# A change to a kernel

A Trainium2 kernel in Tile. Each change is traced through the code before it is run; then its result is given, and at the end why.

## The inputs

From the reference program:

~~~python
D_MODEL = 1024
BATCH = 1
SEQ = 1024
DEPTH = 1
CHUNK = 64
Q_BLOCK = 128
SB_HEADS = 8
SB_HEAD_DIM = 64
SB_WIDTH = SB_HEADS * SB_HEAD_DIM
HG_HEADS = 4
HG_HEAD_DIM = 128
HG_WIDTH = HG_HEADS * HG_HEAD_DIM
N_BRANCH = 2
D_FF = 4 * D_MODEL
IN_COLS = 3 * SB_WIDTH + 4 * HG_WIDTH + N_BRANCH * D_MODEL
EPS = 1e-6
kernel_name = "hybrid_stickbreak_hgrn2_gated_merge"
_drawn_inputs = setup_inputs
def setup_inputs(seed: int = 0) -> dict:
    key = jax.random.key(seed)
    ks = jax.random.split(key, 14)
    f32 = jnp.float32
    def nrm(k, shape, fan_in):
        return jax.random.normal(k, shape, f32) * (fan_in ** -0.5)
    return {
        "x": jax.random.normal(ks[0], (BATCH, SEQ, D_MODEL), f32),
        "norm1_g": 1.0 + 0.05 * jax.random.normal(ks[1], (DEPTH, D_MODEL), f32),
        "w_in": nrm(ks[2], (DEPTH, D_MODEL, IN_COLS), D_MODEL),
        "b_gate": 0.05 * jax.random.normal(ks[3], (DEPTH, N_BRANCH * D_MODEL), f32),
        "lb_logits": 0.5 * jax.random.normal(ks[4], (DEPTH + 1, HG_WIDTH), f32),
        "hg_norm_g": 1.0 + 0.05 * jax.random.normal(ks[5], (DEPTH, HG_WIDTH), f32),
        "w_o_sb": nrm(ks[6], (DEPTH, SB_WIDTH, D_MODEL), SB_WIDTH),
        "w_o_hg": nrm(ks[7], (DEPTH, HG_WIDTH, D_MODEL), HG_WIDTH),
        "w_out": nrm(ks[8], (DEPTH, D_MODEL, D_MODEL), D_MODEL),
        "norm2_g": 1.0 + 0.05 * jax.random.normal(ks[9], (DEPTH, D_MODEL), f32),
        "w_ff1": nrm(ks[10], (DEPTH, D_MODEL, D_FF), D_MODEL),
        "w_ff2": nrm(ks[11], (DEPTH, D_FF, D_MODEL), D_FF),
        "final_g": 1.0 + 0.05 * jax.random.normal(ks[12], (D_MODEL,), f32),
    }
def setup_inputs(seed=0):
    import zlib
    import numpy as np
    out = dict(_drawn_inputs(seed))
    spreads = {}
    factors = {'b_gate': 6.422, 'lb_logits': 2.921, 'hg_norm_g': 3.533}
    for name, (base, spread) in spreads.items():
        noise = np.random.default_rng([zlib.crc32(name.encode()), seed]).standard_normal(out[name].shape)
        drawn = base * np.exp(spread * noise) if base else spread * noise
        out[name] = __import__('jax').numpy.asarray(drawn.astype(out[name].dtype))
    for name, factor in factors.items():
        out[name] = (out[name] * factor).astype(out[name].dtype)
    return out
~~~

## The kernel

This version passes the check below. Parts that the changes do not touch are left out, as marked.

~~~python
from collections import deque
from contextlib import ExitStack
import concourse.bass as bass
import concourse.tile as tile
from concourse import mybir
from concourse._compat import with_exitstack
from concourse.masks import make_identity
F32 = mybir.dt.float32
F32R = mybir.dt.float32r
I32 = mybir.dt.int32
U8 = mybir.dt.uint8
AF = mybir.ActivationFunctionType
ALU = mybir.AluOpType
AX = mybir.AxisListType
PSUM = bass.MemoryType.PSUM
NOSYNC = mybir.DependencyInfo(mybir.DependencyClass.NoSync, mybir.DependencyReason.DATA)
P = 128
T = 1024
D = 1024
NT = T // P
KT = D // P
SBW = 512
HGW = 512
NHS = 8
DHS = 64
NHG = 4
FF = 4096
NG = FF // 512
EPS = 1e-6
C_Q, C_K, C_V = 0, 512, 1024
C_F, C_I, C_QH, C_GH = 1536, 2048, 2560, 3072
C_GA, C_GB = 3584, 4608
# ... lines 33 to 50 left out
):
    nc = tc.nc
    X = x[0]
    OUT = out[0]
    W_IN, W_OSB, W_OHG, W_OUT = w_in[0], w_o_sb[0], w_o_hg[0], w_out[0]
    W_F1, W_F2 = w_ff1[0], w_ff2[0]
    N_FULL, N_HALF = 40, 10
    AHEAD = 2
    cpool = ctx.enter_context(tc.tile_pool(name="consts", bufs=1))
    small = ctx.enter_context(tc.tile_pool(name="small", bufs=2))
    spool = ctx.enter_context(tc.tile_pool(name="slots", bufs=N_FULL))
    hpool = ctx.enter_context(tc.tile_pool(name="halves", bufs=N_HALF))
    wpool = ctx.enter_context(tc.tile_pool(name="wts", bufs=2))
    psum = ctx.enter_context(tc.tile_pool(name="psum", bufs=8, space=PSUM))
    def slot(name, dt=F32):
        return spool.tile([P, 1024], dt, tag="s", name=name)
    def slot_n(name, n, dt=F32):
        if n <= 512:
            return hpool.tile([P, 512], dt, tag="h", name=name)
        return slot(name, dt)
    def bank(name):
        return psum.tile([P, 512], F32, tag="p", name=name)
    class Lane:
        def __init__(self):
            self.ends = []
            self.last = None
            self.gates = ()
    lanes = {"main": Lane(), "fill": Lane()}
    cur = ["main"]
    def after(ins, earlier):
        if earlier is not None and earlier.ins is not ins.ins:
            tc.add_manual_dep(ins.ins, earlier.ins.name, NOSYNC, reason="issue order")
        return ins
    def open_block(name):
        cur[0] = name
        lane = lanes[name]
        lane.gates = (lane.last,)
        if name == "main":
            lane.ends.append(lane.last)
        else:
            ends = lanes["main"].ends
            lane.gates += tuple(ends[-AHEAD : len(ends) - AHEAD + 1])
    def pe(ins):
        lane = lanes[cur[0]]
        for g in lane.gates:
            after(ins, g)
        lane.last = ins
        return ins
    def matmul(*a, **k):
        return pe(nc.tensor.matmul(*a, **k))
    def transpose(dst, src):
        return pe(nc.tensor.transpose(dst, src, ident))
    last_load = [None]
    def load(dst, src):
        last_load[0] = after(nc.sync.dma_start(dst, src), last_load[0])
    def hi_copy(dst, src):
        nc.scalar.copy(dst, src)
    def lo_sub(dst, src, hi):
        nc.vector.tensor_tensor(out=dst, in0=src, in1=hi.bitcast(F32), op=ALU.subtract)
    def hi_lo(h, l, src):
        hi_copy(h, src)
        lo_sub(l, src, h)
    def mul(out, a, b):
        nc.vector.tensor_tensor(out=out, in0=a, in1=b, op=ALU.mult)
    def halves():
        return ((i, slice(i * 512, (i + 1) * 512)) for i in range(2))
    ident = cpool.tile([P, P], F32, tag="ident", name="ident")
    make_identity(nc, ident)
    expo = cpool.tile([P, NT], F32, tag="expo", name="expo")
    nc.gpsimd.memset(expo, -0.5)
    xt = []
    for tb in range(4):
# ... lines 123 to 125 left out
    NPR = 44
# ... lines 127 to 135 left out
    ):
        load(prow[r0 : r0 + n, :], src.rearrange("(a b) -> a b", b=P))
        r0 += n
    pt = bank("ppar")
    pe(nc.tensor.transpose(pt[:, :NPR], prow, ident[:NPR, :NPR]))
    prm = cpool.tile([P, NPR], F32, tag="prm", name="prm")
    nc.vector.tensor_copy(prm, pt[:, :NPR])
    G1, G2, BG, LB0, LB1, HGN = 0, 8, 16, 32, 36, 40
    lb = cpool.tile([P, 4], F32, tag="lb", name="lb")
    oml = cpool.tile([P, 4], F32, tag="oml", name="oml")
    lmx = small.tile([P, 4], F32, tag="lmx", name="lmx")
    le = small.tile([P, 8], F32, tag="le", name="le")
# ... lines 148 to 157 left out
    nc.scalar.activation(le, le, AF.Exp)
    nc.vector.tensor_tensor(out=lmx, in0=le[:, 0:4], in1=le[:, 4:8], op=ALU.add)
    nc.vector.reciprocal(lmx, lmx)
    mul(lb, le[:, 0:4], lmx)
    nc.vector.tensor_scalar(
        out=oml, in0=lb, scalar1=-1.0, scalar2=1.0, op0=ALU.mult, op1=ALU.add
    )
    def inv_rms(ssq, n, inv, name):
        y = small.tile([P, n], F32, tag=f"rs_y{n}", name=f"{name}_y", bufs=4)
        nc.gpsimd.tensor_scalar(
            out=ssq, in0=ssq, scalar1=inv, scalar2=EPS, op0=ALU.mult, op1=ALU.add
        )
        nc.gpsimd.tensor_tensor(out=y, in0=ssq, in1=expo[:, :n], op=ALU.pow)
        return y
    last_evac = [None]
    def token_rstd(src, name):
        scr = slot(f"{name}_scr")
        ssq = small.tile([P, 1], F32, tag="ssq1", name=f"{name}_ss", bufs=4)
        after(nc.scalar.activation(scr, src, AF.Square, accum_out=ssq), last_evac[0])
        return inv_rms(ssq, 1, 1.0 / D, name)
    class Acts:
        def __init__(self, name):
            self.name = name
            self.t = {}
        def make(self, half, kp):
            self.t[half, kp] = (
                slot(f"{self.name}h{half}{kp}", F32R),
                slot(f"{self.name}l{half}{kp}", F32R),
            )
            return self.t[half, kp]
        def mov(self, kt, half):
            h, l = self.t[half, kt // 2]
            c = (kt % 2) * 512
            return h[:, c : c + 512], l[:, c : c + 512]
        def stat(self, kt, tb):
            h, l = self.t[tb // 4, kt // 2]
            c = (kt % 2) * 512 + (tb % 4) * P
            return h[:, c : c + P], l[:, c : c + P]
    def norm_transpose(acts, half, src, gain0, name, lane):
        for kp in range(KT // 2):
            hi, lo = acts.make(half, kp)
            for j, cs in halves():
                kt = 2 * kp + j
                pb = bank(f"{name}t{half}{kt}")
                open_block(lane)
                for b in range(4):
# ... lines 204 to 218 left out
    class Quads:
        def __init__(self):
            self.raw, self.hl, self.s1 = {}, {}, []
        @staticmethod
        def part(t, pr, n):
            return t.rearrange("p (k t) -> p k t", k=2)[:, :, pr * P : (pr + n) * P]
        def fill(self, pr, src, name):
            for kp in range(KT // 2):
                if pr == 0:
                    for q in range(2):
                        self.raw[q, kp] = slot(f"{name}q{q}{kp}")
                pb = bank(f"{name}t{pr}{kp}")
                open_block("fill")
                for q in range(2):
                    for j in range(2):
                        kt, b = 2 * kp + j, 2 * q + j
                        transpose(
                            pb[:, b * P : (b + 1) * P],
                            src[2 * pr + q][:, kt * P : (kt + 1) * P],
                        )
                for q in range(2):
                    last_evac[0] = nc.scalar.copy(
                        self.part(self.raw[q, kp], pr, 1),
                        pb[:, q * 256 : (q + 1) * 256].rearrange("p (k t) -> p k t", k=2),
                    )
        def split(self, i, kp, src, pr=0, n=4):
            if (i, kp) not in self.hl:
                self.hl[i, kp] = tuple(slot(f"sq{n_}{i}{kp}", F32R) for n_ in "hl")
            h, l = (self.part(t, pr, n) for t in self.hl[i, kp])
            hi_lo(h, l, self.part(src, pr, n))
        def plain(self, i, pr, n):
            for kp in range(2):
                self.split(i, kp, self.raw[0, kp + 2 * (i - 1)], pr, n)
        def sums(self, pr, n, first=True, then=True):
            r = self.raw
            def tt(out, a, b, op):
                nc.vector.tensor_tensor(
                    out=self.part(out, pr, n),
                    in0=self.part(a, pr, n),
                    in1=self.part(b, pr, n),
                    op=op,
                )
            for kp in range(2):
                if pr == 0 and first:
                    self.s1.append(slot(f"sq1{kp}"))
                if first:
                    tt(self.s1[kp], r[1, kp], r[1, kp + 2], ALU.add)
                    tt(r[1, kp], r[0, kp], r[1, kp], ALU.subtract)
                    tt(r[0, kp], self.s1[kp], r[0, kp], ALU.subtract)
            for kp in range(2):
                if then:
                    tt(r[0, kp + 2], r[0, kp + 2], r[0, kp], ALU.subtract)
        def sum_form(self, i):
            r = self.raw
            src = {
                6: (r[0, 0], r[0, 1]),
                5: self.s1,
                7: (r[1, 0], r[1, 1]),
                4: (r[1, 2], r[1, 3]),
                3: (r[0, 2], r[0, 3]),
            }[i]
            for kp in range(2):
                self.split(i, kp, src[kp])
        def form(self, i, k, c0=0, n=512):
            h, l = self.hl[i, k // 2]
            c = (k % 2) * 512 + c0
            return h[:, c : c + n], l[:, c : c + n]
    class Unit:
        def __init__(self, name, pieces, wide=False):
            self.name = name
            self.pieces = pieces
            self.wide = wide
            self.raw = None
            self.hl = None
        def load(self):
            if self.raw is not None:
                return
            self.raw = []
            for i, dmas in enumerate(self.pieces):
                r = wpool.tile([P, 1024], F32, tag="raw", name=f"{self.name}r{i}")
                for lo_c, n, src in dmas:
                    kt = src.shape[1]
                    dst = r.rearrange("p (k c) -> p k c", k=kt)
                    load(dst[:, :, lo_c : lo_c + n], src)
                self.raw.append(r)
        def split(self):
            if self.hl is not None:
                return
            self.load()
            self.hl = []
            for i, r in enumerate(self.raw):
                if self.wide:
                    h = slot(f"{self.name}h{i}", F32R)
                    l = slot(f"{self.name}l{i}", F32R)
                else:
                    h = wpool.tile([P, 1024], F32R, tag="whi", name=f"{self.name}h{i}")
                    l = wpool.tile([P, 1024], F32R, tag="wlo", name=f"{self.name}l{i}")
                hi_lo(h, l, r)
                self.hl.append((h, l))
    def cols_unit(name, parts):
        dmas, c = [], 0
        for mat, c0, n in parts:
            dmas.append((c, n, mat[:, c0 : c0 + n].rearrange("(k p) c -> p k c", p=P)))
            c += n
        return Unit(name, [dmas])
    class Stream:
        def __init__(self):
            self.jobs = []
            self.pos = 0
            self.gen = None
        def add(self, units, body):
            self.jobs.append((units, body))
            return len(self.jobs)
        def _start(self):
            units, body = self.jobs[self.pos]
            for u in units:
                u.split()
            if self.pos > 0:
                self.prefetch()
            self.gen = body()
        def prefetch(self):
            nxt = []
            for us, _ in self.jobs[self.pos + 1 :]:
                nxt += [u for u in us if u.hl is None]
                if len(nxt) >= 2:
                    break
            if nxt:
                nxt[0].split()
            if len(nxt) > 1:
                nxt[1].load()
        def step(self):
            if self.gen is None:
                if self.pos >= len(self.jobs):
                    return False
                self._start()
            open_block("fill")
            if next(self.gen, StopIteration) is StopIteration:
                self.gen = None
                self.pos += 1
            return True
        def advance(self, n, upto):
            for _ in range(n):
                if self.pos >= upto or not self.step():
                    return
        def finish(self, upto):
            while self.pos < upto:
                if not self.step():
                    return
    st = Stream()
    def three(ps, wh, wl, xh, xl, first, last, goes_on=False):
        matmul(ps, wh, xh, start=first, stop=False, skip_group_check=goes_on)
        matmul(ps, wh, xl, start=False, stop=False, skip_group_check=goes_on)
        matmul(ps, wl, xh, start=False, stop=last, skip_group_check=goes_on)
    def proj_half(ps, hl, mov, nk, half, wcol=lambda k: k * P):
        wh, wl = hl
        for kt in range(nk):
            c = wcol(kt)
            xh, xl = mov(kt, half)
            three(ps, wh[:, c : c + P], wl[:, c : c + P], xh, xl, kt == 0, kt == nk - 1)
            if kt % 2 == 1:
                yield
    def proj_jobs(group, acts):
        def body():
            for half in range(2):
                for name, unit, ep in group:
                    ps = bank(f"{name}_{half}")
                    yield from proj_half(ps, unit.hl[0], acts.mov, KT, half)
                    ep(ps, half)
        return st.add([u for _, u, _ in group], body)
    def token_steps(name, unit, acts, tbs, epilogue):
        for tb in tbs:
            ps = bank(f"{name}_{tb}")[:, 0:256]
            for kt in range(KT):
                sh, sl = acts.stat(kt, tb)
                wh, wl = unit.hl[kt // 4]
                cs = slice((kt % 4) * 256, (kt % 4 + 1) * 256)
                three(ps, sh, sl, wh[:, cs], wl[:, cs], kt == 0, kt == KT - 1)
                if kt == 3:
                    yield
            epilogue(ps, tb)
            yield
    def wide_unit(name, mat, c0):
        return Unit(
            name,
            [
                [
                    (
                        0,
                        256,
                        mat[k * 512 : (k + 1) * 512, c0 : c0 + 256].rearrange(
                            "(k p) c -> p k c", p=P
                        ),
                    )
                ]
                for k in range(2)
            ],
            wide=True,
        )
    xn = Acts("xn")
    def norm1_half(half):
        for b in range(4):
            t = xt[4 * half + b]
            r = token_rstd(t, f"n1_{half}{b}")
            nc.vector.tensor_scalar(out=t, in0=t, scalar1=r, scalar2=None, op0=ALU.mult)
        yield
        yield from norm_transpose(xn, half, xt, G1, "xn", "main")
    vt, qk, osb = {}, {}, {}
    def v_epilogue(quad):
        def ep(ps, tb):
            if tb % 2 == 0:
                vt[quad, tb // 2] = slot(f"V{quad}_{tb // 2}", F32R)
            V = vt[quad, tb // 2].rearrange("p (t h s d) -> p t h s d", t=2, h=4, s=2)
            src = ps.rearrange("p (h d) -> p h d", h=4)
            hi_lo(V[:, tb % 2, :, 0, :], V[:, tb % 2, :, 1, :], src)
        return ep
    def v_stat(h, tb):
        c = ((tb % 2) * 4 + h % 4) * P
        return vt[h // 4, tb // 2][:, c : c + P]
    def qk_epilogue(h):
        def ep(ps, half):
            if half == 0:
                qk[h] = tuple(slot(f"{n}{h}", F32R) for n in ("QH", "QL", "KS"))
            QH, QL, KS = qk[h]
            cs = slice(half * 512, (half + 1) * 512)
            hi_copy(KS[0:64, cs], ps[64:128])
            hi_copy(QH[0:64, cs], ps[0:64])
            lo_sub(KS[64:128, cs], ps[64:128], KS[0:64, cs])
            lo_sub(QL[0:64, cs], ps[0:64], QH[0:64, cs])
            for Q in (QH, QL):
                nc.gpsimd.dma_start(Q[64:128, cs].bitcast(F32), Q[0:64, cs].bitcast(F32))
        return ep
    def v_unit(quad):
        return wide_unit(f"wv{quad}", W_IN, C_V + quad * 256)
    def v_job(quad):
        unit = v_unit(quad)
        return st.add(
            [unit], lambda: token_steps(f"pjv{quad}", unit, xn, range(NT), v_epilogue(quad))
        )
    def qk_item(h):
        u = cols_unit(f"wqk{h}", [(W_IN, C_Q + h * DHS, DHS), (W_IN, C_K + h * DHS, DHS)])
        return f"pjqk{h}", u, qk_epilogue(h)
    def first_job():
        name, u_qk, ep = qk_item(0)
        u_v = v_unit(0)
        def body():
            for half in range(2):
                if half == 1:
                    u_v.split()
                    st.prefetch()
                ps = bank(f"{name}_{half}")
                yield from proj_half(ps, u_qk.hl[0], xn.mov, KT, half)
                ep(ps, half)
            yield from token_steps("pjv0", u_v, xn, range(NT), v_epilogue(0))
        return st.add([u_qk], body)
    j_qk = {0: first_job()}
    for h in range(1, NHS):
# ... lines 475 to 477 left out
    QB_ORDER = (7, 0, 6, 1, 5, 2, 4, 3)
# ... lines 479 to 481 left out
    def scores(h, qb):
        open_block("main")
        nk = (qb + 1) * P
        QH, QL, KS = qk[h]
        bt, rm = slot_n(f"bt{h}_{qb}", nk), slot_n(f"rm{h}_{qb}", nk)
        for s0 in range(0, nk, 512):
            m = min(nk - s0, 512)
            n = max(m, 256)
            z = bank(f"z{h}_{qb}_{s0}")
            for i, Q in enumerate((QH, QL)):
                matmul(
# ... lines 493 to 497 left out
                )
            cs = slice(s0, s0 + m)
            nc.scalar.activation(rm[:, cs], z[:, :m], AF.Sigmoid, scale=-0.125)
            nc.scalar.activation(bt[:, cs], z[:, :m], AF.Sigmoid, scale=0.125)
        for t, fill in ((rm, 1.0), (bt, 0.0)):
            lastsel[0] = nc.gpsimd.affine_select(
                out=t[:, nk - P : nk],
# ... lines 505 to 508 left out
                compare_op=ALU.is_gt,
                fill=fill,
            )
        zs[h, qb] = (bt, rm)
    def weights(h, qb):
        nk = (qb + 1) * P
        bt, rm = zs[h, qb]
        rr = rm[:, :nk][:, ::-1]
        nc.vector.tensor_tensor_scan(
            out=rr, data0=rr, data1=rr, initial=1.0, op0=ALU.mult, op1=ALU.min
        )
        mul(bt[:, : nk - 1], bt[:, : nk - 1], rm[:, 1:nk])
    def turn(h, qb):
# ... lines 522 to 525 left out
        if (h, qc) not in wTt:
            wTt[h, qc] = [
                tuple(
                    slot_n(f"wT{n}{h}_{qc}_{k0}", 256 * min(nkb - k0, 4), F32R).rearrange(
                        "p (k q) -> p k q", q=256
                    )
                    for n in "hl"
                )
                for k0 in range(0, nkb, 4)
            ]
        tiles = wTt[h, qc]
        qs = slice(par * P, (par + 1) * P)
        if par == 0:
            for t in tiles[-1]:
                after(nc.gpsimd.memset(t[:, (nkb - 1) % 4, qs].bitcast(F32), 0.0), lastsel[0])
        for i, (th, tl) in enumerate(tiles):
            n = min(qb + 1 - 4 * i, 4)
            if n <= 0:
                continue
            pw = bank(f"pw{h}_{qb}_{i}")
            for kb in range(n):
                s0 = (4 * i + kb) * P
                transpose(pw[:, kb * P : (kb + 1) * P], bt[:, s0 : s0 + P])
            hi_lo(
                th[:, 0:n, qs], tl[:, 0:n, qs], pw[:, : n * P].rearrange("p (k q) -> p k q", q=P)
            )
        seen[h, qc] = seen.get((h, qc), 0) + 1
        return (h, qc) if seen[h, qc] == 2 else None
    def values(h, qc):
        open_block("main")
        tiles = wTt.pop((h, qc))
        nkb = 2 * qc + 2
        po = bank(f"po{h}_{qc}")[:, 0:256]
        for kb in range(nkb):
            for i in range(2):
                matmul(
                    po,
                    v_stat(h, kb),
                    tiles[kb // 4][i][:, kb % 4, :],
                    start=kb == 0 and i == 0,
                    stop=kb == nkb - 1 and i == 1,
                )
        pair, r = h // 2, (h % 2) * DHS
# ... lines 569 to 573 left out
        nc.vector.tensor_tensor(
            out=osb[pair][r : r + DHS, qc * 256 : (qc + 1) * 256],
            in0=po[r : r + DHS, :],
            in1=tmp[r : r + DHS, :],
            op=ALU.add,
        )
    hg, ohg = {}, {}
    def hg_slot(h, key, half):
        if half == 0:
            hg[h, key] = slot(f"{key}{h}")
        return hg[h, key][:, half * 512 : (half + 1) * 512]
    def f_epilogue(h):
        def ep(ps, half):
# ... lines 587 to 592 left out
            nc.vector.tensor_scalar(
# ... lines 594 to 597 left out
                op0=ALU.mult,
                op1=ALU.add,
            )
        return ep
    def i_job(h):
        unit = wide_unit(f"wi{h}", W_IN, C_I + h * P)
        def ep(ps, tb):
            for j in range(2):
                if tb == 0:
                    hg[h + j, "v"] = slot(f"v{h + j}")
                nc.scalar.copy(hg[h + j, "v"][:, tb * P : (tb + 1) * P], ps[:, j * P : (j + 1) * P])
        return st.add([unit], lambda: token_steps(f"pji{h}", unit, xn, range(NT), ep))
    def silu_epilogue(h, key):
        def ep(ps, half):
            t = hg_slot(h, key, half)
            nc.scalar.activation(t, ps, AF.Sigmoid)
            mul(t, ps, t)
        return ep
    j_hg = {}
    for h in range(NHG):
# ... lines 618 to 621 left out
        ):
            if key == "g" and h % 2 == 0:
                i_job(h)
            u = cols_unit(f"w{key}{h}", [(W_IN, c0 + h * P, P)])
# ... lines 626 to 629 left out
    def make_masks():
# ... lines 631 to 634 left out
        for l in range(6):
# ... lines 636 to 638 left out
            m = cpool.tile([P, P], U8, tag=f"mask{l}", name=f"mask{l}")
# ... lines 640 to 643 left out
    def chunks(t):
        return t.rearrange("p (c t) -> p c t", t=P)
    def over_chunks(t):
        return t.unsqueeze(1).to_broadcast([P, 4, P])
    def hg_levels(h):
        dec, k, q = (hg[h, n] for n in ("pp", "k", "q"))
        sc = hg[h, "sc"] = slot(f"sc{h}")
        def scores_of(name):
            open_block("main")
            banks = []
            for half in range(2):
                S = bank(f"{name}_{half}")
                for c in range(4):
                    cs = slice((4 * half + c) * P, (4 * half + c + 1) * P)
                    matmul(S[:, c * P : (c + 1) * P], k[:, cs], q[:, cs], start=True, stop=True)
                banks.append(S)
            return banks
        banks = scores_of(f"sd{h}")
        for half, cs in halves():
            mul(q[:, cs], q[:, cs], dec[:, cs])
        for half, cs in halves():
            mul(chunks(sc[:, cs]), chunks(banks[half]), over_chunks(ident))
        yield
        for l in range(7):
            H = 1 << l
            n = 512 // (2 * H)
            if l < 6:
                banks = scores_of(f"sl{h}_{l}")
            else:
                open_block("main")
                S = bank(f"sl{h}_{l}")
                for c in range(NT):
                    matmul(
                        S[0:H, c * H : (c + 1) * H],
                        k[:, c * P : c * P + H],
                        q[:, c * P + H : (c + 1) * P],
                        start=True,
                        stop=True,
                    )
            for half, cs in halves():
# ... lines 684 to 701 left out
    def hg_tail(h):
        dec, k, q, g, v, sc = (hg.pop((h, n)) for n in ("pp", "k", "q", "g", "v", "sc"))
        fc = small.tile([P, NT], F32, tag="fc", name=f"fc{h}")
# ... lines 705 to 707 left out
        for half in range(2):
            n = 4 - half
            pk = bank(f"pk{h}_{half}")
            for c in range(n):
                cs = slice((4 * half + c) * P, (4 * half + c + 1) * P)
                transpose(pk[:, c * P : (c + 1) * P], kh[:, cs])
            nc.scalar.copy(ktk[:, half * 512 : half * 512 + n * P], pk[:, : n * P])
        yield
        open_block("main")
        for half in range(2):
            pkv = bank(f"pkv{h}_{half}")
            for j in range(4 - half):
                c = 4 * half + j
                cs, js = slice(c * P, (c + 1) * P), slice(j * P, (j + 1) * P)
                matmul(pkv[:, js], ktk[:, cs], v[:, cs], start=True, stop=True)
                dst = Ss[:, (c + 1) * P : (c + 2) * P]
                if c == 0:
                    nc.vector.tensor_copy(dst, pkv[:, js])
                else:
                    nc.vector.scalar_tensor_tensor(
# ... lines 728 to 731 left out
                        op0=ALU.mult,
                        op1=ALU.add,
                    )
        yield
        ons = []
        for half in range(2):
            open_block("main")
            po = bank(f"pho{h}_{half}")
            ssq = small.tile([P, 4], F32, tag="ssq4", name=f"hss{h}_{half}")
            sq = small.tile([P, P], F32, tag="sq", name=f"hsq{h}_{half}", bufs=1)
            for j in range(4):
                c = 4 * half + j
                cs, js = slice(c * P, (c + 1) * P), slice(j * P, (j + 1) * P)
                matmul(po[:, js], sc[:, cs], v[:, cs], start=True, stop=c == 0)
                if c:
                    matmul(po[:, js], qh[:, cs], Ss[:, cs], start=False, stop=True)
                nc.scalar.activation(sq, po[:, js], AF.Square, accum_out=ssq[:, j : j + 1])
            rstd = inv_rms(ssq, 4, 1.0 / P, f"hn{h}_{half}")
            on = slot_n(f"hon{h}_{half}", 512)
            mul(chunks(on), chunks(po), rstd.unsqueeze(2).to_broadcast([P, 4, P]))
            ons.append(on)
            yield
        for half, cs in halves():
            open_block("main")
            pot = bank(f"pot{h}_{half}")
            for j in range(4):
                js = slice(j * P, (j + 1) * P)
                transpose(pot[:, js], ons[half][:, js])
            nc.vector.scalar_tensor_tensor(
                out=g[:, cs],
                in0=pot,
                scalar=prm[:, HGN + h : HGN + h + 1],
                in1=g[:, cs],
                op0=ALU.mult,
                op1=ALU.mult,
            )
            yield
        ohg[h] = g
    class Split:
        def __init__(self, name):
            self.name = name
            self.t = {}
        def put(self, i, src):
            h, l = slot(f"{self.name}h{i}", F32R), slot(f"{self.name}l{i}", F32R)
            hi_lo(h, l, src)
            self.t[i] = (h, l)
        def mov(self, kt, half):
            h, l = self.t[kt]
            s = slice(half * 512, (half + 1) * 512)
            return h[:, s], l[:, s]
    a_sb, a_hg = Split("asb"), Split("ahg")
    mg, gate = {}, {}
    mgs = Acts("ms")
    def merged_split(half, kp):
        hi, lo = mgs.make(half, kp)
        for j, cs in halves():
            hi_lo(hi[:, cs], lo[:, cs], mg[2 * kp + j][:, half * 512 : (half + 1) * 512])
    def gate_epilogue(which, cb):
        def ep(ps, half):
            if half == 0:
                gate[which, cb] = slot(f"g{which}{cb}")
            b = prm[:, BG + which * KT + cb : BG + which * KT + cb + 1]
            dst = gate[which, cb][:, half * 512 : (half + 1) * 512]
            nc.scalar.activation(dst, ps, AF.Sigmoid, bias=b)
        return ep
    def out_job(which, cp):
        mat = (W_OSB, W_OHG)[which]
        src = mat[:, cp * 256 : (cp + 1) * 256].rearrange("(k p) c -> p k c", p=P)
        unit = Unit(f"wo{which}{cp}", [[(0, 256, src)]])
        acts = (a_sb, a_hg)[which]
        def body():
            if which == 1 and cp == 3:
                for kp in range(3):
                    merged_split(1, kp)
            for half, cs in halves():
                for j in range(2):
                    cb = 2 * cp + j
                    ps = bank(f"py{which}{cb}_{half}")
                    yield from proj_half(
                        ps, unit.hl[0], acts.mov, 4, half, lambda k: k * 256 + j * P
                    )
                    g = gate[which, cb][:, cs]
                    if which == 0:
                        if half == 0:
                            mg[cb] = slot(f"mg{cb}")
                        mul(mg[cb][:, cs], ps, g)
                    else:
                        mul(g, ps, g)
                        nc.vector.tensor_tensor(
                            out=mg[cb][:, cs], in0=mg[cb][:, cs], in1=g, op=ALU.add
                        )
                if which == 1 and (half == 0 or cp == 3):
                    merged_split(half, cp)
        return st.add([unit], body)
    j_out = {}
    for which in range(2):
        for cp in range(4):
            for cb in (2 * cp, 2 * cp + 1):
                c0 = (C_GA, C_GB)[which] + cb * P
                u = cols_unit(f"wg{which}{cb}", [(W_IN, c0, P)])
                proj_jobs([(f"pjg{which}{cb}", u, gate_epilogue(which, cb))], xn)
            j_out[which, cp] = out_job(which, cp)
    hres = []
    scratch = ctx.enter_context(
        tc.tile_pool(name="scratch", bufs=1, space=bass.MemoryType.DRAM)
    )
    def dram(name, shape):
        return scratch.tile(shape, F32, tag=name, name=name)
    hn = Quads()
    hsrc, hd = {}, {}
    g2b = [None]
    def norm2_token(tb):
        r = token_rstd(hres[tb], f"n2_{tb}")
        yield
        hsrc[tb] = slot(f"hn{tb}")
        nc.vector.scalar_tensor_tensor(
            out=hsrc[tb], in0=hres[tb], scalar=r, in1=g2b[0], op0=ALU.mult, op1=ALU.mult
        )
        hd[tb] = dram(f"hd{tb}", [P, D])
        nc.sync.dma_start(hd[tb], hres[tb])
    def wout_job(n):
        cs = slice(n * 256, (n + 1) * 256)
        unit = wide_unit(f"wout{n}", W_OUT, n * 256)
        def body():
            for tb in range(NT):
                if n == 0:
                    hres.append(slot(f"h{tb}"))
                    load(hres[tb], X[tb * P : (tb + 1) * P, :])
                ps = bank(f"pw{n}_{tb}")[:, 0:256]
                for kt in range(KT):
                    sh, sl = mgs.stat(kt, tb)
                    wh, wl = unit.hl[kt // 4]
                    c = (kt % 4) * 256
                    three(
                        ps, sh, sl, wh[:, c : c + 256], wl[:, c : c + 256], kt == 0, kt == KT - 1
                    )
                nc.vector.tensor_tensor(
                    out=hres[tb][:, cs], in0=hres[tb][:, cs], in1=ps, op=ALU.add
                )
                yield
        return st.add([unit], body)
    for n in range(4):
        j_wout = wout_job(n)
    NPAIR, NCH = FF // 256, FF // 512
    ad = [dram(f"ad{c}", [P, 7, 2, 512]) for c in range(NCH)]
    def half(name, dt=F32):
        return hpool.tile([P, 512], dt, tag="h", name=name)
    def relu_square(dst, src):
        nc.scalar.activation(dst, src, AF.Relu)
        nc.scalar.activation(dst, dst, AF.Square)
    def add(out, a, b):
        nc.vector.tensor_tensor(out=out, in0=a, in1=b, op=ALU.add)
    def sub(out, a, b):
        nc.vector.tensor_tensor(out=out, in0=a, in1=b, op=ALU.subtract)
    class UpPair:
        def __init__(self, j):
            self.j = j
        def load(self):
            self.raw = []
            for i in range(2):
                if self.j in (1, 2):
                    r = slot(f"w1_{self.j}r{i}")
                else:
                    r = wpool.tile([P, 1024], F32, tag="raw", name=f"w1_{self.j}r{i}")
                r = r.rearrange("p (k c) -> p k c", k=4)
                src = W_F1[i * 512 : (i + 1) * 512, self.j * 256 : (self.j + 1) * 256]
                load(r, src.rearrange("(k p) c -> p k c", p=P))
                self.raw.append(r)
        def split(self):
            j = self.j
            r0, r1 = self.raw
            c_h, c_l = (
                half(f"b11{n}{j}", F32R).rearrange("p (k c) -> p k c", k=4) for n in "hl"
            )
            hi_lo(c_h, c_l, r0[:, :, 0:P])
            d_h, d_l = (
                wpool.tile([P, 1024], F32R, tag=t, name=f"{t}u{j}").rearrange(
                    "p (k c) -> p k c", k=4
                )
                for t in ("whi", "wlo")
            )
            hi_lo(d_h, d_l, r1)
            self.w = {
                1: (c_h, c_l),
                2: (d_h[:, :, 0:P], d_l[:, :, 0:P]),
                3: (d_h[:, :, P:], d_l[:, :, P:]),
            }
        def sums(self):
            r0, r1 = self.raw
            b11, b12, b21, b22 = (r[:, :, c : c + P] for r in (r0, r1) for c in (0, P))
            sub(b11, b12, b11)
            sub(b12, b22, b12)
            sub(b22, b22, b11)
            sub(b21, b21, b22)
        def sum_split(self, i):
            h, l = (
                slot(f"t{i}{n}{self.j}", F32R).rearrange("p (k c) -> p k c", k=4) for n in "hl"
            )
            hi_lo(h, l, self.raw[i])
            for m, c in ((5, 0), (7, P)) if i == 0 else ((4, 0), (6, P)):
                self.w[m] = (h[:, :, c : c + P], l[:, :, c : c + P])
        def product(self, i, ps, start, stop=False, c0=0, n=512):
            open_block("fill")
            wh, wl = self.w[i]
            for k in range(4):
                xh, xl = hn.form(i, k, c0, n)
                three(
                    ps[:, c0 : c0 + n], wh[:, k], wl[:, k], xh, xl, start and k == 0, k == 3, True
                )
        def put(self, m, t, n=1):
            dst = ad[self.j // 2][:, m - 1 : m - 1 + n, self.j % 2, :]
            nc.sync.dma_start(dst, t.rearrange("p (m t) -> p m t", m=n))
        def w1(self, c0=0, n=512):
            if c0 == 0:
                self.W = bank(f"pW{self.j}")
                self.p1 = half(f"p1_{self.j}")
            self.product(1, self.W, True, False, c0, n)
            nc.scalar.copy(self.p1[:, c0 : c0 + n], self.W[:, c0 : c0 + n])
        def w2(self, c0=0, n=512):
            self.product(2, self.W, False, True, c0, n)
            if c0 + n == 512:
                self.a11 = half(f"a11_{self.j}")
                relu_square(self.a11, self.W)
                self.put(3, self.a11)
        def x6(self):
            self.X = bank(f"pX{self.j}")
            self.product(6, self.X, True)
            self.u2 = half(f"u2_{self.j}")
            add(self.u2, self.p1, self.X)
        def y5(self):
            self.Y = bank(f"pY{self.j}")
            self.product(5, self.Y, True)
        def x7(self):
            self.product(7, self.X, False)
            self.a22 = half(f"a22_{self.j}")
            add(self.a22, self.p1, self.X)
            add(self.a22, self.a22, self.Y)
            relu_square(self.a22, self.a22)
            self.put(4, self.a22)
        def x4(self):
            self.product(4, self.X, False, True)
            add(self.p1, self.p1, self.X)
            self.s12 = slot(f"s12_{self.j}")
            add(self.s12[:, 0:512], self.a11, self.a22)
            relu_square(self.p1, self.p1)
        def x4_end(self):
            add(self.s12[:, 512:1024], self.p1, self.a22)
            self.put(1, self.s12, 2)
            sub(self.p1, self.p1, self.a11)
            self.put(6, self.p1)
        def y3(self):
            self.product(3, self.Y, False, True)
            add(self.u2, self.u2, self.Y)
            relu_square(self.u2, self.u2)
        def y3_end(self):
            s5 = half(f"s5_{self.j}")
            add(s5, self.a11, self.u2)
            self.put(5, s5)
            sub(self.u2, self.u2, self.a22)
            self.put(7, self.u2)
    pairs = [UpPair(j) for j in range(NPAIR)]
    def prepare(j):
        if j < NPAIR:
            u = pairs[j]
            u.load()
            u.split()
            u.sums()
            u.sum_split(1)
            u.sum_split(0)
# ... lines 1001 to 1036 left out
    GROUPS = (
# ... lines 1038 to 1042 left out
    LANDS = {
# ... lines 1044 to 1053 left out
    def half_ssq(tb, n):
        ssq = small.tile([P, 1], F32, tag=f"fss{n}", name=f"fss{tb}_{n}", bufs=8)
# ... lines 1056 to 1060 left out
        if n == 0:
            nc.gpsimd.tensor_scalar(
                out=ssq, in0=ssq, scalar1=1.0 / D, scalar2=EPS, op0=ALU.mult, op1=ALU.add
            )
        else:
            nc.gpsimd.tensor_scalar(
                out=ssq, in0=ssq, scalar1=1.0 / D, scalar2=fin[tb, 0], op0=ALU.mult, op1=ALU.add
            )
    def finish_tokens(tb):
        r = small.tile([P, 1], F32, tag="rs_y1", name=f"fr{tb}", bufs=4)
        nc.gpsimd.tensor_tensor(out=r, in0=fin[tb, 1], in1=expo[:, 0:1], op=ALU.pow)
        y = slot(f"y{tb}")
        for n, cs in halves():
            if tb % 2 == 1 and n == 0:
                nc.scalar.mul(y[:, cs], hres[tb][:, cs], r)
            else:
# ... lines 1077 to 1081 left out
    def two_rows(t):
        return t.rearrange("p (k c) -> p k c", k=2)
    steps = [(gi, c) for gi in range(len(GROUPS)) for c in range(NCH)]
    NST = len(steps)
    din, ops, pmb = {}, {}, {}
    def down_load(i):
# ... lines 1088 to 1090 left out
        s_, raw = {}, {}
        for m, b0, b1, _ in GROUPS[gi]:
            for q in (b0, b1):
                if q is None or q in raw:
                    continue
                if not raw:
                    t = wpool.tile([P, 1024], F32, tag="raw", name=f"w2_{i}{q}")
# ... lines 1098 to 1108 left out
    def down_split(i):
# ... lines 1110 to 1112 left out
        s_, raw = din.pop(i)
        ops[i] = []
        for n_, (m, b0, b1, sign) in enumerate(GROUPS[gi]):
            tag = f"{m}_{c}"
            src = raw[b0]
            if b1 is not None:
                src = raw["12" if m == 3 else b1]
                (add if sign > 0 else sub)(src, raw[b0], raw[b1])
            if n_ == 0 and i < NST - 1:
                th, tl = (
                    two_rows(wpool.tile([P, 1024], F32R, tag=n, name=f"{n}d{tag}"))
                    for n in ("whi", "wlo")
                )
            else:
                th, tl = (two_rows(slot(f"t{n}{tag}", F32R)) for n in "hl")
            hi_lo(th, tl, src)
            sh, sl = (two_rows(slot(f"s{n}{tag}", F32R)) for n in "hl")
            hi_lo(sh, sl, s_[m])
            ops[i].append((m, sh, sl, th, tl))
    def down_products(c, tb, m, sh, sl, th, tl):
        open_block("fill")
        if c == 0:
            pmb[m, tb] = bank(f"pm{m}_{tb}")
        ts_ = slice(tb * P, (tb + 1) * P)
        for k in range(2):
            three(
                pmb[m, tb], sh[:, k, ts_], sl[:, k, ts_], th[:, k], tl[:, k],
                c == 0 and k == 0, c == NCH - 1 and k == 1,
            )
    def land(m, tb):
        for q, sign in LANDS[m]:
            h = hres[2 * tb + int(q[0]) - 1]
            cs = slice((int(q[1]) - 1) * 512, int(q[1]) * 512)
            (add if sign > 0 else sub)(h[:, cs], h[:, cs], pmb[m, tb])
    def mlp_down():
        for i, (gi, c) in enumerate(steps):
            last = gi == len(GROUPS) - 1
            down_load(i + 2)
            down_split(i + 1)
            if last and c == NCH - 2:
                continue
            if not last or c < NCH - 2:
                for o in ops[i]:
                    for tb in range(4):
                        down_products(c, tb, *o)
                        if c == NCH - 1:
                            land(o[0], tb)
            else:
                for tb in range(4):
                    for b in (1, 0):
                        down_products(c - b, tb, *ops[i - b][0])
                    land(6, tb)
                    half_ssq(2 * tb + 1, 1)
                    if tb:
                        finish_tokens(2 * tb - 1)
                finish_tokens(NT - 1)
            if i < NT - 1:
                for tb in (0, 1) if i == 0 else (i + 1,):
                    hres[tb] = slot(f"hb{tb}")
                    load(hres[tb], hd[tb])
            if gi == 1 and c == 0:
                gfb[0] = slot("gf")
                load(gfb[0], final_g.partition_broadcast(P))
            if last and c < 4:
                half_ssq(2 * c, 0)
                half_ssq(2 * c, 1)
                finish_tokens(2 * c)
                half_ssq(2 * c + 1, 0)
                mul(hres[2 * c + 1][:, 0:512], hres[2 * c + 1][:, 0:512], gfb[0][:, 0:512])
    for _ in norm1_half(0):
        pass
    st.jobs[0][0][0].load()
    for tb in range(4, NT):
        t = slot(f"x{tb}")
        load(t, X[tb * P : (tb + 1) * P, :])
        xt.append(t)
    st.advance(4, 1)
    for _ in norm1_half(1):
        pass
    st.finish(j_qk[0])
    make_masks()
    n_fill = 9 * (j_hg[0] - j_qk[0]) + 16
    ready = deque()
    done = 0
    scores(*items[0])
    weights(*items[0])
    scores(*items[1])
    for i, it in enumerate(items):
        if i + 1 < len(items):
            weights(*items[i + 1])
        if i + 2 < len(items):
            st.finish(j_qk[items[min(i + 4, len(items) - 1)][0]])
            scores(*items[i + 2])
        want = (i + 1) * n_fill // len(items)
        st.advance(want - done, j_hg[1])
        done = want
        r = turn(*it)
        if ready:
            values(*ready.popleft())
        if r:
            ready.append(r)
    while ready:
        values(*ready.popleft())
    st.finish(j_hg[0])
    FILL = (2.8, 2.8, 2.8, 3, 4)
    owed = 0.0
    turns = 0
    for h in range(NHG + 1):
        lev = hg_levels(h) if h < NHG else iter(())
        tail = hg_tail(h - 1) if h > 0 else iter(())
        upto = (j_hg[2], j_hg[3], j_hg[3] + 2, j_out[0, 1], j_out[0, 3])[h]
        going = True
        while going:
            going = False
            if h == NHG - 2:
                p = len(a_sb.t)
                turns += 1
                if turns > 3 and p < 4:
                    a_sb.put(p, osb[p])
            for g in (lev, tail):
                if next(g, StopIteration) is not StopIteration:
                    going = True
                    owed += FILL[h]
                    st.advance(int(owed), upto)
                    owed -= int(owed)
        if h + 1 < NHG:
            st.finish(j_hg[h + 1])
    st.finish(j_out[0, 3])
    for h in range(NHG):
        a_hg.put(h, ohg[h])
    st.finish(j_out[1, 3])
    first = pairs[:2]
    st.finish(j_wout - 2)
    st.advance(4, j_wout - 1)
    first[0].load()
    first[0].split()
    first[0].sums()
    st.finish(j_wout - 1)
    first[1].load()
    g2b[0] = slot("g2b")
    load(g2b[0], norm2_g[0].partition_broadcast(P))
    for tb in range(NT):
        st.advance(1, j_wout)
        if tb == 1:
            first[1].split()
            first[1].sums()
        if tb % 2 == 1 and tb > 2:
            hn.fill(tb // 2 - 1, hsrc, "hn")
        if tb in (4, 6):
            hn.plain(1, tb // 2 - 2, 1)
            hn.plain(2, tb // 2 - 2, 1)
        if tb == 4:
            hn.sums(0, 1)
        side = norm2_token(tb)
        next(side)
        if tb == NT - 1:
            hn.plain(1, 2, 1)
            hn.plain(2, 2, 1)
            hn.sums(1, 1)
        for _ in side:
            pass
    st.finish(j_wout)
    pairs[2].load()
    for u in first:
        u.w1(0, 256)
    for u in first:
        u.sum_split(1)
    for u in first:
        u.w2(0, 256)
    hn.fill(3, hsrc, "hn")
    hn.plain(1, 3, 1)
    hn.plain(2, 3, 1)
    for u in first:
        u.w1(256, 256)
    for u in first:
        u.w2(256, 256)
    hn.sums(2, 2, then=False)
    hn.sum_form(6)
    for u in first:
        u.x6()
    for u in first:
        u.sum_split(0)
    hn.sum_form(5)
    for u in first:
        u.y5()
    hn.sum_form(7)
    for u in first:
        u.x7()
    hn.sums(2, 2, first=False)
    hn.sum_form(4)
    pairs[2].split()
    pairs[2].sums()
    hn.sum_form(3)
    mlp_up()
    mlp_down()
_INS = [
    "x", "norm1_g", "w_in", "b_gate", "lb_logits", "hg_norm_g", "w_o_sb", "w_o_hg", "w_out",
    "norm2_g", "w_ff1", "w_ff2", "final_g",
]
_OUTS = [((1, 1024, 1024), "float32")]
def kernel(**inputs):
    import numpy as _np
    import concourse.bacc as _bacc
    import concourse.tile as _tile
    from concourse import mybir as _mybir
    from concourse.bass_utils import run_bass_kernel_spmd as _run
    nc = _bacc.Bacc("TRN2", target_bir_lowering=False, num_devices=1)
    arrays, args = {}, []
    for name in _INS:
        a = _np.ascontiguousarray(inputs[name])
        arrays[f"in_{name}_dram"] = a
        args.append(
            nc.dram_tensor(
                f"in_{name}_dram", a.shape, _mybir.dt.from_np(a.dtype), kind="ExternalInput"
            ).ap()
        )
    for i, (shape, dtype) in enumerate(_OUTS):
        dt = _mybir.dt.from_np(_np.dtype(dtype))
        args.append(nc.dram_tensor(f"out_{i}_dram", shape, dt, kind="ExternalOutput").ap())
    with _tile.TileContext(nc) as tc:
        kernel_body(tc, *args)
    r = _run(nc, [arrays], core_ids=[0])
    got = tuple(r.results[0][f"out_{i}_dram"] for i in range(len(_OUTS)))
    return got[0]
~~~

## The check

Each version is built for the chip and then run in the instruction-level simulator with its race detector on. The run must end, and the outputs must be finite and agree with the reference within bounds. A version can fail by a data race, a semaphore race, a deadlock, NaN or inf, wrong values, a read of memory that it has not written, or a refusal by the build. The simulator fills memory that was never written with NaN and refuses most reads of bytes that still belong to an earlier tile. Tile gives a tile its slot at its first write; tiles of one tag take their slots in the order in which the code first writes them, while other ready work may be reordered; a deadlock over slots is found when the kernel is built. The race detector takes semaphore waits and drains, with what follows from them, as order. Queue order serves between TensorE's matmuls and transposes, except in the row-tile case below; on another engine it does not order a compute instruction's write after an earlier compute instruction's read, whatever the distance. It also counts as data races, when nothing orders them, two engines on one PSUM bank and 32-partition quadrant, reads included; two matmuls from different row tiles of one tiling mode into one bank and quadrant; and two Pool instructions in which different Q7 cores both read or both write the same 16 partitions, the cores being counted from each operand's start partition. A wait on an engine's compute instruction covers its earlier compute instructions. Most reads of SBUF or PSUM bytes last written under another tensor's name are refused, padding included.

## Change 1, to the kernel above

~~~diff
--- before.py
+++ after.py
@@ -822,6 +822,8 @@
                         )
                 if which == 1 and (half == 0 or cp == 3):
                     merged_split(half, cp)
+                    if cp == 3:
+                        st.prefetch()
         return st.add([unit], body)
     j_out = {}
     for which in range(2):
@@ -850,27 +852,34 @@
         hd[tb] = dram(f"hd{tb}", [P, D])
         nc.sync.dma_start(hd[tb], hres[tb])
     def wout_job(n):
-        cs = slice(n * 256, (n + 1) * 256)
-        unit = wide_unit(f"wout{n}", W_OUT, n * 256)
+        cs = slice(n * 512, (n + 1) * 512)
+        units = [
+            Unit(
+                f"wout{n}{i}",
+                [[(0, 512, W_OUT[i * 256 : (i + 1) * 256, cs].rearrange("(k p) c -> p k c", p=P))]],
+                wide=True,
+            )
+            for i in range(4)
+        ]
         def body():
             for tb in range(NT):
                 if n == 0:
                     hres.append(slot(f"h{tb}"))
                     load(hres[tb], X[tb * P : (tb + 1) * P, :])
-                ps = bank(f"pw{n}_{tb}")[:, 0:256]
+                    if tb in AHEAD_AT:
+                        st.prefetch()
+                ps = bank(f"pw{n}_{tb}")
                 for kt in range(KT):
                     sh, sl = mgs.stat(kt, tb)
-                    wh, wl = unit.hl[kt // 4]
-                    c = (kt % 4) * 256
-                    three(
-                        ps, sh, sl, wh[:, c : c + 256], wl[:, c : c + 256], kt == 0, kt == KT - 1
-                    )
+                    wh, wl = (w[:, kt % 2 * 512 : (kt % 2 + 1) * 512] for w in units[kt // 2].hl[0])
+                    three(ps, sh, sl, wh, wl, kt == 0, kt == KT - 1)
                 nc.vector.tensor_tensor(
                     out=hres[tb][:, cs], in0=hres[tb][:, cs], in1=ps, op=ALU.add
                 )
                 yield
-        return st.add([unit], body)
-    for n in range(4):
+        return st.add(units, body)
+    AHEAD_AT = (2, 4, 6)
+    for n in range(2):
         j_wout = wout_job(n)
     NPAIR, NCH = FF // 256, FF // 512
     ad = [dram(f"ad{c}", [P, 7, 2, 512]) for c in range(NCH)]
@@ -1243,7 +1252,7 @@
     st.finish(j_out[1, 3])
     first = pairs[:2]
     st.finish(j_wout - 2)
-    st.advance(4, j_wout - 1)
+    st.advance(7, j_wout - 1)
     first[0].load()
     first[0].split()
     first[0].sums()
@@ -1256,12 +1265,12 @@
         if tb == 1:
             first[1].split()
             first[1].sums()
-        if tb % 2 == 1 and tb > 2:
-            hn.fill(tb // 2 - 1, hsrc, "hn")
-        if tb in (4, 6):
-            hn.plain(1, tb // 2 - 2, 1)
-            hn.plain(2, tb // 2 - 2, 1)
-        if tb == 4:
+        if tb in (4, 5, 7):
+            hn.fill((4, 5, 7).index(tb), hsrc, "hn")
+        if tb in (5, 6):
+            hn.plain(1, tb - 5, 1)
+            hn.plain(2, tb - 5, 1)
+        if tb == 5:
             hn.sums(0, 1)
         side = norm2_token(tb)
         next(side)
~~~

### Trace

1. The hunks, in order.
- `out_job` body: an extra `st.prefetch()` after `merged_split(half, cp)` when `which == 1`, `cp == 3`; touches tags "raw" (2 bufs) and "s" (40).
- `wout_job`: 512 columns per job, four `wide=True` units of one [128, 1024] piece; `ps` is a full bank; extra `st.prefetch()` at tb 2, 4, 6 of job 0; two jobs instead of four.
- `st.advance(4, …)` becomes `st.advance(7, …)`.
- Final loop: `hn.fill` at tb 4, 5, 7; `hn.plain` at 5, 6; `hn.sums(0, 1)` at 5.

2. Shapes and indices. The source is `W_OUT[i*256:(i+1)*256, cs]` as [128, 2, 512]; `kt = src.shape[1]` is 2, so `dst[:, :, 0:512]` is [128, 2, 512] and fills the whole raw tile. Column `k*512 + c` of partition p holds row `i*256 + k*128 + p`. For kt 0: unit 0, columns 0:512, rows 0–127. For kt 5: unit 2, columns 512:1024, rows 640–767 = 5·128 onward. For kt 7: unit 3, rows 896–1023. These match `mgs.stat(kt, tb)`. The output is 512 fp32, one bank, which is the limit that the Trainium skill, "PSUM — Partial Sum Buffer", gives for one matmul. `start` is set on kt 0 only. `AHEAD_AT` is bound before any `body` runs.

3. Job numbering. Let J be `j_out[1, 3]`; wout jobs have indices J and J+1, and `j_wout` = J+2. `st.finish(j_wout - 2)` has nothing to do. `advance(7, J+1)` runs tb 0–6 of job 0. `finish(J+1)` runs tb 7 and the ending step. Each loop trip then runs one tb of job 1, and its add completes `hres[tb]` (both column halves) before `norm2_token(tb)` reads it.

4. Prefetch by hand. Units are A0–A3 (job 0) and B0–B3 (job 1).
- Start of gate job cb 7: out unit split, A0 loaded.
- Start of out job (1,3): A0 split, A1 loaded.
- After half 0: A1 split, A2 loaded.
- After half 1: A2 split, A3 loaded.
- `_start` of job J: A3 split; prefetch splits B0, loads B1.
- tb 2: B1 split, B2 loaded. tb 4: B2 split, B3 loaded. tb 6: B3 split, no load.
- `_start` of job J+1: all split, `nxt` empty.

Is a raw tile read before it is written? `split` calls `self.load()` first, and each load covers the tile fully.

5. Raw slots. Each raw tile's only readers are its `hi_lo`, traced before the load after next, so two slots rotate. All B raws are split by tb 6; `first[0].load()` (two "raw" tiles) follows the seventh step, which explains the constant 7. `first[1]` and `pairs[2]` use `slot`. Can the chained loads form a cycle? The order is X0, X1, X2, B2, X3, X4, B3, X5, X6. B2's load waits on B0's split, B3's on B1's; both splits need only two free "s" slots each, which makes step 6 decide.

6. Count of "s" slots, first stretch. In out job (1,3) at entry: xn is dead after gate cb 7, `a_hg` 8, `mg` 8, gates 2, `mgs` (0,0..2) 6, A0 2: 26. `merged_split(1, 0..2)` adds 6 and frees mg0–5: 26. After half 0: +2 mgs, +2 A1: 30. After half 1 `a_hg` and gates die (20); +2 mgs, mg6–7 die, +2 A2: 22. Job J: A3 and B0 give mgs 16 + 8 + 2 = 26. Through tb 6: hres 7, B1–B3 6: 39. Then `first[0]` uses "raw", "h", "whi"/"wlo" only. hres7 makes 40. Full, but job J's tb 7 needs no further slot, and its matmuls free A (8): 32. `first[1].load()` 2 and `g2b` 1 come later in the code: 35. Could they take a slot ahead of hres7? Tiles of one tag are first written in code order, and `load` chains them as well.

7. Count in the final loop, from 35; `scr` is one transient slot per trip.
- tb 0–3: hsrc0–3: 39. `scr` of tb 3 is taken at 38 and released. After job 1's tb 3 matmuls, `mgs.stat` (`tb // 4`) no longer reads half 0: −8, 31.
- tb 4: `fill(0)` adds 8 raw tiles, freeing hsrc0–1 at its end: peak 39, then 37; hsrc4: 38.
- tb 5: `fill(1)` frees hsrc2–3: 36. `plain(1,0,1)` adds `hl[1,0]`, `hl[1,1]` (4): 40. `plain(2,0,1)` needs 4 more, `sums` 2 more, then `scr`, hsrc5.

Is that a deadlock? The next large release is mgs half 1 and B (16), after job 1's tb 7 matmuls. If those wait on anything that needs a new "s" slot, a cycle exists.

8. What do the tb 6 and tb 7 matmuls wait on? `open_block("fill")` gates them behind `lane.last`. tb 6 follows the `fill(1)` transposes, which read hsrc2–3 and write banks; their copies go into raw tiles already allocated. tb 7's `advance` comes before `fill(2)` in the code, so its gate is tb 6's last matmul. Banks: after `pw` tb 5 come four `fill(1)` banks, `pw` tb 6, `pw` tb 7, all evacuable without an "s" slot, as the adds write into `hres`. Other ready work may be reordered past the stalled splits, so tb 6 and tb 7 run and free 16 slots: 24. The backlog then needs 4 + 2 + hsrc5–7 + `scr`, about 34. `fill(2)` needs hsrc4–5, which arrive after that release; nothing earlier waits on it except through `lane.last` for later blocks. In the passing version the comparable peak is 8 hres + 8 mgs + 4 weights + 3 + hsrc 3 + raw 8 + 8 + 2, also above 40 in code order, so it resolves only by the same deferral.

9. Manual edges. `token_rstd` goes `after(last_evac[0])`, from tb 4 on an earlier `fill` copy; the edge points backwards in code. At tb 7 the square follows `fill(2)`'s copies, which depend on hsrc5, not on hsrc7.

10. Quads order. `fill(pr)` reads `src[2pr]`, `src[2pr+1]`: pr 0 at tb 4, pr 1 at tb 5 (hsrc2–3), pr 2 at tb 7 (hsrc4–5); all written. `plain(·,0,1)` at 5, `(·,1,1)` at 6, `(·,2,1)` at tb 7 after `fill(2)`. `sums` overwrites `r[0,·]`: `sums(0,1)` follows plain 0, `sums(1,1)` follows plain 1, `sums(2,2)` follows plain 2 and 3. Each part is split before it is changed.

11. `mlp_up` is left out; the printed lines change none of its inputs. Pool sizes are unchanged.

12. Weighing. Indices, write-before-read and accumulation flags close. The open risk is slot deadlock at build: tag "s" reaches exactly 40 at hres7 and stalls at tb 5. The first is closed by A's release after tb 7 of job J; the second by `st.advance(1, j_wout)` standing before `hn.fill` at tb 7, which leaves the freeing matmuls independent of stalled tiles. The forecast is a pass.

Verdict before the run: it passes the check (chance of passing: 69 in 100).

### Result

The version passed the check. It also gave the right result on a Trainium2 chip.

## Why change 1 passed

A near version deadlocked:

~~~text
DeadlockException: Deadlock detected!
Tile w1_0r1_7402 (needed by I-7403, InstDMACopy from kernel.py::105) is waiting for a slot of tag 'raw' of pool 'wts' (bufs=2); all of that tag's slots are held by w1_0r0_7400, wout13r0_7344.
If the tiles on a line above must be live at the same time, raise bufs= for their tag or give some of them another tag.
  line 1341, in kernel: with _tile.TileContext(nc) as tc:
~~~

From that version to this one:

~~~diff
--- before.py
+++ after.py
@@ -1253,5 +1253,5 @@
     first = pairs[:2]
     st.finish(j_wout - 2)
-    st.advance(6, j_wout - 1)
+    st.advance(7, j_wout - 1)
     first[0].load()
     first[0].split()
~~~

The tightest place is tag "raw" (`bufs=2`). `first[0].load()` needs both slots: `split` and `sums` read `r0` and `r1`, and `r0` lives on until `sum_split(0)`. The last `wout` unit is loaded by the prefetch at tb 4 and split only by the one at tb 6. `st.advance(7, j_wout - 1)` runs tb 0–6, so that split is traced before `first[0].load()`.

With `advance(6, …)` only tb 0–5 precede it. The message shows the result: `w1_0r1_7402` waits while `w1_0r0_7400` and `wout13r0_7344` hold both slots. The message does not print the rest of the cycle; from the code it is likely this. `wout13r0` is released after its `hi_lo`, which writes two "s" tiles traced after `h6`. Tiles of one tag are first written in code order (the check's stated rule), so they follow `load(hres[tb], …)` of tb 6. `load` chains that DMA through `last_load` behind the stuck load of `w1_0r1`. Reordering cannot break this loop.

The deciding rule is Tile's slot rule plus the code's load chain; no skill page is involved. In the earlier kernel the last `wout` unit was already split when the preceding job started, so `advance(4, …)` was safe. The chip result comes from its own run.

The trace in hindsight. The forecast was right. Steps 4–5 decided it by tying 7 to the tb 6 split; step 12 left that risk unranked.

Step 7: the totals from "hsrc0–3: 39" to "`hl[1,1]` (4): 40" are false. `hres[tb]` dies after its store to `hd[tb]` (if left-out `mlp_up` does not read it), giving 27 after tb 3, 35 there, 39 after `plain(2,0,1)`, 41 at the second `s1`. "taken at 38" is false: 27.

Step 8: "also above 40 in code order" is false for the earlier kernel: 4+8+4+3+2+8+8+2 = 39. "The backlog then needs 4 + 2 + hsrc5–7 + `scr`, about 34" is false too: the 24 already hold both plains and one `s1`, and each of hsrc5–7 replaces its `hres`, so the peak is about 26; and hsrc4 arrives before that release, only hsrc5 after it. The deferral argument still holds here.

Step 11 rested on left-out lines. The build settles both "s" slot doubts.

To carry over. When prefetches are moved in a two-slot tag, check that the held tile's last reader is traced before a later allocation that needs both slots. Follow the load-order chain and same-tag write order to see whether that reader can still run.
